# Per-group selectable order of the TensorE matmuls inside each accumulation step, for the gate/up and down projections

A Trainium2 kernel in Tile, reviewed for correctness before it was run.

## The reference

~~~python
import math
import jax, jax.numpy as jnp
from jax import lax
import numpy as np
D_MODEL = 2048
BATCH = 1
SEQ = 256
DEPTH = 1
N_META = 16
BLOCK = 128
LEAD_PAD = BLOCK - N_META
WINDOW = 128
ATT_HEADS = 16
ATT_KV_HEADS = 4
ATT_HEAD_DIM = 64
ATT_GROUP = ATT_HEADS // ATT_KV_HEADS
REL_BUCKETS = 32
REL_MAX_DIST = 128
RET_HEADS = 8
RET_QK_DIM = 128
RET_V_DIM = 256
D_ATT = ATT_HEADS * ATT_HEAD_DIM
D_KV = ATT_KV_HEADS * ATT_HEAD_DIM
D_RQK = RET_HEADS * RET_QK_DIM
D_RV = RET_HEADS * RET_V_DIM
D_FF = -(-8 * D_MODEL // (3 * 256)) * 256
IN_SPLITS = [D_ATT, D_KV, D_KV, D_RQK, D_RQK, D_RV, D_RV, D_MODEL, D_MODEL]
D_IN = sum(IN_SPLITS)
IN_OFFSETS = [int(o) for o in np.cumsum(IN_SPLITS)[:-1]]
NORM_EPS = 1e-5
NEG = -1e30
kernel_name = "hybrid_swa_sink_retention_gated_block"
def rmsnorm(x, gain):
    xf = x.astype(jnp.float32)
    y = xf * lax.rsqrt(jnp.mean(xf * xf, axis=-1, keepdims=True) + NORM_EPS)
    return (y * gain.astype(jnp.float32)).astype(x.dtype)
def t5_bucket(rel):
    n = jnp.maximum(rel, 0)
    max_exact = REL_BUCKETS // 2
    large = max_exact + (jnp.log(jnp.maximum(n, 1).astype(jnp.float32) / max_exact)
                         / math.log(REL_MAX_DIST / max_exact) * (REL_BUCKETS - max_exact)).astype(jnp.int32)
    large = jnp.minimum(large, REL_BUCKETS - 1)
    return jnp.where(n < max_exact, n, large)
def attention_position_terms(rel_bias, n_blocks):
    i = jnp.arange(BLOCK, dtype=jnp.int32)
    j = jnp.arange(2 * BLOCK, dtype=jnp.int32)
    blk = jnp.arange(n_blocks, dtype=jnp.int32)
    q_pos = blk[:, None] * BLOCK + i[None, :]
    k_pos = (blk[:, None] - 1) * BLOCK + j[None, :]
    rel_band = i[:, None] + BLOCK - j[None, :]
    band_valid = ((k_pos[:, None, :] >= BLOCK)
                  & (rel_band[None] >= 0) & (rel_band[None] < WINDOW))
    band_bias = rel_bias[t5_bucket(rel_band)].astype(jnp.float32)
    band_bias = band_bias.transpose(2, 0, 1).reshape(ATT_KV_HEADS, ATT_GROUP, BLOCK, 2 * BLOCK)
    meta_pos = LEAD_PAD + jnp.arange(N_META, dtype=jnp.int32)
    rel_meta = q_pos[:, :, None] - meta_pos[None, None, :]
    meta_valid = rel_meta >= 0
    meta_bias = rel_bias[t5_bucket(rel_meta)].astype(jnp.float32)
    meta_bias = meta_bias.transpose(0, 3, 1, 2).reshape(n_blocks, ATT_KV_HEADS, ATT_GROUP, BLOCK, N_META)
    return band_bias, band_valid, meta_bias, meta_valid
def sliding_window_attention(q, k, v, sinks, band_bias, band_valid, meta_bias, meta_valid):
    B, Lp = q.shape[:2]
    N = Lp // BLOCK
    dtype = q.dtype
    qb = q.reshape(B, N, BLOCK, ATT_KV_HEADS, ATT_GROUP, ATT_HEAD_DIM)
    kb = k.reshape(B, N, BLOCK, ATT_KV_HEADS, ATT_HEAD_DIM)
    vb = v.reshape(B, N, BLOCK, ATT_KV_HEADS, ATT_HEAD_DIM)
    zero = jnp.zeros_like(kb[:, :1])
    k_band = jnp.concatenate([jnp.concatenate([zero, kb[:, :-1]], axis=1), kb], axis=2)
    v_band = jnp.concatenate([jnp.concatenate([zero, vb[:, :-1]], axis=1), vb], axis=2)
    k4 = k.reshape(B, Lp, ATT_KV_HEADS, ATT_HEAD_DIM)
    v4 = v.reshape(B, Lp, ATT_KV_HEADS, ATT_HEAD_DIM)
    k_meta = k4[:, LEAD_PAD:BLOCK]
    v_meta = v4[:, LEAD_PAD:BLOCK]
    scale = ATT_HEAD_DIM ** -0.5
    s_band = jnp.einsum('bnihgd,bnjhd->bnhgij', qb, k_band).astype(jnp.float32) * scale
    s_meta = jnp.einsum('bnihgd,bmhd->bnhgim', qb, k_meta).astype(jnp.float32) * scale
    s_band = jnp.where(band_valid[None, :, None, None], s_band + band_bias, NEG)
    s_meta = jnp.where(meta_valid[None, :, None, None], s_meta + meta_bias[None], NEG)
    sink = sinks.astype(jnp.float32).reshape(1, 1, ATT_KV_HEADS, ATT_GROUP, 1, 1)
    m = jnp.maximum(jnp.maximum(s_band.max(-1, keepdims=True), s_meta.max(-1, keepdims=True)), sink)
    p_band = jnp.exp(s_band - m)
    p_meta = jnp.exp(s_meta - m)
    inv = 1.0 / (p_band.sum(-1, keepdims=True) + p_meta.sum(-1, keepdims=True) + jnp.exp(sink - m))
    o = (jnp.einsum('bnhgij,bnjhd->bnihgd', (p_band * inv).astype(dtype), v_band)
         + jnp.einsum('bnhgim,bmhd->bnihgd', (p_meta * inv).astype(dtype), v_meta))
    return o.reshape(B, Lp, D_ATT)
def rotate_every_two(x):
    x1 = x[..., ::2]
    x2 = x[..., 1::2]
    return jnp.stack([-x2, x1], axis=-1).reshape(x.shape)
def retention(q, k, v, g, valid, pos):
    B, Lp = q.shape[:2]
    N = Lp // BLOCK
    C = BLOCK
    dtype = q.dtype
    f32 = jnp.float32
    q = q.astype(f32).reshape(B, Lp, RET_HEADS, RET_QK_DIM)
    k = k.astype(f32).reshape(B, Lp, RET_HEADS, RET_QK_DIM)
    v = v.astype(f32).reshape(B, Lp, RET_HEADS, RET_V_DIM)
    angle = jnp.repeat(1.0 / (10000.0 ** jnp.linspace(0.0, 1.0, RET_QK_DIM // 2, dtype=f32)), 2)
    theta = pos.astype(f32)[:, None] * angle[None, :]
    sin = jnp.sin(theta)[None, :, None, :]
    cos = jnp.cos(theta)[None, :, None, :]
    q = q * cos + rotate_every_two(q) * sin
    k = (k * cos + rotate_every_two(k) * sin) * (RET_QK_DIM ** -0.5)
    vmask = valid[None, :, None, None]
    k = jnp.where(vmask, k, 0.0)
    v = jnp.where(vmask, v, 0.0)
    log_decay = jnp.log(1.0 - 2.0 ** (-5.0 - jnp.arange(RET_HEADS, dtype=f32)))
    qc = q.reshape(B, N, C, RET_HEADS, RET_QK_DIM)
    kc = k.reshape(B, N, C, RET_HEADS, RET_QK_DIM)
    vc = v.reshape(B, N, C, RET_HEADS, RET_V_DIM)
    idx = jnp.arange(C, dtype=f32)
    diff = idx[:, None] - idx[None, :]
    intra_decay = jnp.where(diff[None] >= 0,
                            jnp.exp(log_decay[:, None, None] * jnp.maximum(diff, 0.0)[None]), 0.0)
    s = jnp.einsum('bnihd,bnjhd->bnhij', qc, kc) * intra_decay
    o_intra = jnp.einsum('bnhij,bnjhe->bnihe', s, vc)
    k_w = kc * jnp.exp((C - 1 - idx)[:, None] * log_decay[None, :])[None, None, :, :, None]
    kv = jnp.einsum('bnjhd,bnjhe->bnhde', k_w, vc)
    chunk_decay = jnp.exp(log_decay * C)[None, :, None, None]
    def step(state, kv_n):
        return chunk_decay * state + kv_n, state
    _, s_before = lax.scan(step, jnp.zeros((B, RET_HEADS, RET_QK_DIM, RET_V_DIM), f32),
                           jnp.moveaxis(kv, 1, 0))
    s_before = jnp.moveaxis(s_before, 0, 1)
    q_w = qc * jnp.exp((idx + 1.0)[:, None] * log_decay[None, :])[None, None, :, :, None]
    o_cross = jnp.einsum('bnihd,bnhde->bnihe', q_w, s_before)
    o = (o_intra + o_cross).reshape(B, Lp, RET_HEADS, RET_V_DIM)
    o = o * lax.rsqrt(jnp.mean(o * o, axis=-1, keepdims=True) + NORM_EPS)
    o = o.reshape(B, Lp, D_RV) * jax.nn.silu(g.astype(f32))
    return o.astype(dtype)
def hybrid_layer(h, norm1, w_in, sinks, w_attn_br, w_ret_br, w_out, norm2, w_gate_up, w_down,
                 band_bias, band_valid, meta_bias, meta_valid, valid, pos):
    xn = rmsnorm(h, norm1)
    u = xn @ w_in
    aq, ak, av, rq, rk, rv, rg, gate_a, gate_r = jnp.split(u, IN_OFFSETS, axis=-1)
    a = sliding_window_attention(aq, ak, av, sinks, band_bias, band_valid, meta_bias, meta_valid) @ w_attn_br
    r = retention(rq, rk, rv, rg, valid, pos) @ w_ret_br
    merged = jax.nn.sigmoid(gate_a) * a + jax.nn.sigmoid(gate_r) * r
    h = h + merged @ w_out
    xn2 = rmsnorm(h, norm2)
    gu = xn2 @ w_gate_up
    g, up = jnp.split(gu, [D_FF], axis=-1)
    return h + (jax.nn.silu(g) * up) @ w_down
def setup_inputs(seed: int = 0) -> dict:
    key = jax.random.key(seed)
    ks = jax.random.split(key, 13)
    f32 = jnp.float32
    nrm = lambda k, shape, s: jax.random.normal(k, shape, f32) * s
    return {
        "x": nrm(ks[0], (BATCH, SEQ, D_MODEL), 1.0),
        "meta_tokens": nrm(ks[1], (N_META, D_MODEL), 1.0),
        "rel_bias": nrm(ks[2], (REL_BUCKETS, ATT_HEADS), 0.5),
        "norm1": 1.0 + nrm(ks[3], (DEPTH, D_MODEL), 0.02),
        "w_in": nrm(ks[4], (DEPTH, D_MODEL, D_IN), D_MODEL ** -0.5),
        "attn_sinks": nrm(ks[5], (DEPTH, ATT_HEADS), 1.0),
        "w_attn_br": nrm(ks[6], (DEPTH, D_ATT, D_MODEL), D_ATT ** -0.5),
        "w_ret_br": nrm(ks[7], (DEPTH, D_RV, D_MODEL), D_RV ** -0.5),
        "w_out": nrm(ks[8], (DEPTH, D_MODEL, D_MODEL), D_MODEL ** -0.5),
        "norm2": 1.0 + nrm(ks[9], (DEPTH, D_MODEL), 0.02),
        "w_gate_up": nrm(ks[10], (DEPTH, D_MODEL, 2 * D_FF), D_MODEL ** -0.5),
        "w_down": nrm(ks[11], (DEPTH, D_FF, D_MODEL), D_FF ** -0.5),
        "norm_f": 1.0 + nrm(ks[12], (D_MODEL,), 0.02),
    }
def reference(x, meta_tokens, rel_bias, norm1, w_in, attn_sinks, w_attn_br, w_ret_br, w_out,
              norm2, w_gate_up, w_down, norm_f):
    B, S, D = x.shape
    Lp = S + BLOCK
    n_blocks = Lp // BLOCK
    lead = jnp.zeros((B, LEAD_PAD, D), x.dtype)
    meta = jnp.broadcast_to(meta_tokens.astype(x.dtype)[None], (B, N_META, D))
    h = jnp.concatenate([lead, meta, x], axis=1)
    pos = jnp.arange(Lp, dtype=jnp.int32) - LEAD_PAD
    valid = pos >= 0
    band_bias, band_valid, meta_bias, meta_valid = attention_position_terms(rel_bias, n_blocks)
    for l in range(DEPTH):
        h = hybrid_layer(h, norm1[l], w_in[l], attn_sinks[l], w_attn_br[l], w_ret_br[l], w_out[l],
                         norm2[l], w_gate_up[l], w_down[l],
                         band_bias, band_valid, meta_bias, meta_valid, valid, pos)
    h = rmsnorm(h, norm_f)
    return h[:, BLOCK:]
_drawn_inputs = setup_inputs
def setup_inputs(seed=0):
    import zlib
    import numpy as np
    out = dict(_drawn_inputs(seed))
    spreads = {}
    factors = {'norm1': 4.002, 'attn_sinks': 64.0, 'norm2': 3.941, 'norm_f': 8.434}
    for name, (base, spread) in spreads.items():
        noise = np.random.default_rng([zlib.crc32(name.encode()), seed]).standard_normal(out[name].shape)
        drawn = base * np.exp(spread * noise) if base else spread * noise
        out[name] = __import__('jax').numpy.asarray(drawn.astype(out[name].dtype))
    for name, factor in factors.items():
        out[name] = (out[name] * factor).astype(out[name].dtype)
    return out
~~~

## The kernel before

This version passed the check below.

~~~python
from collections import deque
from contextlib import ExitStack
import concourse.bass as bass
import concourse.tile as tile
from concourse import mybir
from concourse._compat import with_exitstack
from concourse.masks import make_identity
F32 = mybir.dt.float32
F32R = mybir.dt.float32r
BF16 = mybir.dt.bfloat16
AF = mybir.ActivationFunctionType
ALU = mybir.AluOpType
D = 2048
S = 256
NM = 16
T = NM + S
KD = D // 128
D_FF = 5632
KF = D_FF // 128
EPS = 1e-5
NEG = -1e30
AQ, AK, RQ, RK, RV, RG, GA, GR = 0, 1024, 1536, 2560, 3584, 5632, 7680, 9728
NREL = 400
SWAP = [i ^ 1 for i in range(32)]
class Group:
    def __init__(self, w, cols, kt, kind, rhs, evac, n=S, split=False, before=None, after=None):
        self.w, self.cols, self.kt, self.kind, self.rhs, self.evac = w, cols, kt, kind, rhs, evac
        self.n, self.split, self.before, self.after = n, split, before, after
        self.raw = {}
        self.parts = {}
        self.ps = [None, None]
@with_exitstack
def hybrid_block_kernel(ctx: ExitStack, tc: tile.TileContext, x, meta, rel_bias, norm1, w_in, sinks,
                        w_attn_br, w_ret_br, w_out, norm2, w_gate_up, w_down, norm_f,
                        c_rot, c_dec, c_hot, out):
    nc = tc.nc
    x, out = x[0], out[0]
    w_in, w_attn_br, w_ret_br = w_in[0], w_attn_br[0], w_ret_br[0]
    w_out, w_gate_up, w_down = w_out[0], w_gate_up[0], w_down[0]
    def open_pool(name, bufs, side="left", space=None):
        st = ExitStack()
        kw = {"space": space} if space is not None else {"side": side}
        return st, st.enter_context(tc.tile_pool(name=name, bufs=bufs, **kw))
    const = ctx.enter_context(tc.tile_pool(name="const", bufs=1))
    wraw = ctx.enter_context(tc.tile_pool(name="wraw", bufs=3))
    wsp = ctx.enter_context(tc.tile_pool(name="wsp", bufs=4))
    ev = ctx.enter_context(tc.tile_pool(name="ev", bufs=2))
    dram = ctx.enter_context(tc.tile_pool(name="dram", bufs=1, space=bass.MemoryType.DRAM))
    psm = ctx.enter_context(tc.tile_pool(name="psm", bufs=3, space=bass.MemoryType.PSUM))
    psa = ctx.enter_context(tc.tile_pool(name="psa", bufs=2, space=bass.MemoryType.PSUM))
    def aux():
        return psa.tile([128, 512], F32, name="aux")
    mm = nc.tensor.matmul
    ident = const.tile([128, 128], F32, name="ident")
    make_identity(nc, ident)
    ones = const.tile([128, 128], F32, name="ones")
    nc.gpsimd.memset(ones, 1.0)
    mhalf = const.tile([128, 8], F32, name="mhalf")
    nc.gpsimd.memset(mhalf, -0.5)
    early = const.tile([128, 1], F32, name="early")
    nc.scalar.activation(out=early, in_=ones[:, 0:1], func=AF.Square)
    gain1 = const.tile([128, KD], F32, name="gain1")
    gain2 = const.tile([128, KD], F32, name="gain2")
    sink = const.tile([128, 16], F32, name="sink")
    r1 = const.tile([128, T], F32, name="r1")
    r8 = const.tile([128, S], F32, name="r8")
    def twice(t):
        return t.unsqueeze(1).broadcast_to([128, 2, t.shape[-1]])
    ss1 = const.tile([128, 3, 4], F32, name="ss1")
    ms1 = const.tile([128, 4], F32, name="ms1")
    def load(g, c):
        raw = wraw.tile([128, 4, 512], F32, name="raw")
        rows = g.w[c * 512:(c + 1) * 512, :].rearrange("(k p) n -> p k n", p=128)
        c0, c1 = g.cols
        if c1 == c0 + 256 and not (g is groups[0] and c == 0):
            nc.sync.dma_start(out=raw, in_=rows[:, :, c0:c0 + 512])
        else:
            if c == 0 and g is groups[0]:
                load_x_half(0)
            nc.sync.dma_start(out=raw[:, :, 0:256], in_=rows[:, :, c0:c0 + 256])
            if c == 0 and g is groups[0]:
                load_x_half(1)
            nc.sync.dma_start(out=raw[:, :, 256:512], in_=rows[:, :, c1:c1 + 256])
        g.raw[c] = raw
    def split(g, c, half):
        raw = g.raw[c]
        if g.kind == "w":
            src, shape = raw[:, :, half * 256:(half + 1) * 256], [128, 4, 256]
        else:
            src, shape = raw[:, 2 * half:2 * half + 2, :], [128, 2, 512]
        hi = wsp.tile(shape, F32R, name="hi")
        lo = wsp.tile(shape, F32R, name="lo")
        n = 2 if g is groups[0] and c == 0 else 1
        for i in range(n):
            j = slice(i * shape[1] // n, (i + 1) * shape[1] // n)
            g.last_split = nc.scalar.copy(out=hi[:, j], in_=src[:, j])
            nc.vector.tensor_tensor(out=lo[:, j], in0=src[:, j], in1=hi[:, j].bitcast(F32), op=ALU.subtract)
        g.parts[c, half] = hi, lo
    def multiply(g, c, half, toks=(0, 1)):
        hi, lo = g.parts[c, half]
        nk = g.kt
        if g.kind == "w":
            if c == 0:
                g.ps[half] = psm.tile([128, 2, 512], F32, name="ps")
            ps = g.ps[half]
            for k in range(4):
                kt = 4 * c + k
                first, last = kt == 0, kt == nk - 1
                xhi, xlo, xhl = g.rhs(kt)
                for ct in range(2):
                    wh, wl = hi[:, k, ct * 128:(ct + 1) * 128], lo[:, k, ct * 128:(ct + 1) * 128]
                    if g.split:
                        full = ps[:, ct, :].rearrange("p (a n) -> p a n", a=2)
                        if last:
                            mm(out=ps[:, ct, 0:S], lhsT=wl, rhs=xhi, start=False, stop=False)
                            mm(out=full, lhsT=wh, rhs=xhl, start=False, stop=True)
                        else:
                            mm(out=full, lhsT=wh, rhs=xhl, start=first, stop=False)
                            mm(out=ps[:, ct, 0:S], lhsT=wl, rhs=xhi, start=False, stop=False)
                    else:
                        o = ps[:, ct, 0:g.n]
                        mm(out=o, lhsT=wh, rhs=xhi, start=first, stop=False)
                        mm(out=o, lhsT=wh, rhs=xlo, start=False, stop=False)
                        mm(out=o, lhsT=wl, rhs=xhi, start=False, stop=last)
        else:
            if c == 0 and half == 0:
                g.ps[0] = psm.tile([128, 2, 512], F32, name="ps")
                g.ps[1] = psm.tile([128, 2, 512], F32, name="ps") if g is groups[-1] else g.ps[0]
            for k in range(2):
                kt = 4 * c + 2 * half + k
                xhi, xlo, _ = g.rhs(kt)
                for t in toks:
                    tok = slice(t * 128, (t + 1) * 128)
                    o = g.ps[t][:, t, :]
                    mm(out=o, lhsT=xlo[:, tok], rhs=hi[:, k, :], start=kt == 0, stop=False)
                    mm(out=o, lhsT=xhi[:, tok], rhs=lo[:, k, :], start=False, stop=False)
                    mm(out=o, lhsT=xhi[:, tok], rhs=hi[:, k, :], start=False, stop=kt == nk - 1)
    side = deque()
    def pump(n):
        while n > 0 and side:
            try:
                next(side[0])
                n -= 1
            except StopIteration:
                side.popleft()
    def drain():
        while side:
            pump(1)
    xn_st, xnp = open_pool("xn", 1)
    xn = xnp.tile([128, KD, 2, T], F32R, name="xn")
    a_st, a_pool = open_pool("a", 1, "right")
    a_hl = a_pool.tile([128, 8, 2, S], F32R, name="a_hl")
    xs_st, xs = open_pool("xs", 1, "right")
    xt = xs.tile([128, 2, D], F32, name="xt")
    mt = xs.tile([NM, D], F32, name="mt")
    g_sb = xs.tile([16, 2, 128], F32, name="g_sb")
    hot = xs.tile([32, NREL], F32, name="hot")
    rb = xs.tile([32, 16], F32, name="rb")
    tb = xs.tile([16, NREL], F32, name="tb")
    rot = xs.tile([128, 2, T], F32, name="rot")
    tbd = dram.tile([16, NREL], F32, name="tbd")
    nc.scalar.dma_start(out=g_sb[:, 0, :], in_=norm1.rearrange("o (k p) -> (o k) p", p=128))
    def load_x(q):
        sl = slice(q * 512, (q + 1) * 512)
        if q > 0:
            nc.sync.dma_start(out=xt[:, :, sl], in_=x[:, sl].rearrange("(t p) n -> p t n", p=128))
            nc.sync.dma_start(out=mt[:, sl], in_=meta[:, sl])
    def load_x_half(i):
        sl = slice(i * 256, (i + 1) * 256)
        nc.sync.dma_start(out=xt[:, :, sl], in_=x[:, sl].rearrange("(t p) n -> p t n", p=128))
        nc.sync.dma_start(out=mt[:, sl], in_=meta[:, sl])
    nc.scalar.dma_start(out=g_sb[:, 1, :], in_=norm2.rearrange("o (k p) -> (o k) p", p=128))
    def gains(i, dst):
        p = aux()
        nc.tensor.transpose(out=p[:, 0:16], in_=g_sb[:, i, :], identity=ident[0:16, 0:16])
        nc.vector.tensor_copy(out=dst, in_=p[:, 0:16])
    def split_t(p, dst, gain):
        nc.scalar.activation(out=dst[:, 0, :], in_=p, func=AF.Copy, scale=gain)
        nc.vector.scalar_tensor_tensor(out=dst[:, 1, :], in0=p, scalar=gain, in1=dst[:, 0, :].bitcast(F32),
                                       op0=ALU.mult, op1=ALU.subtract)
    sq = xs.tile([128, 512], F32, name="sq")
    def norm_chunk(q):
        if q == 0:
            gains(0, gain1)
        for k in range(4):
            kt = 4 * q + k
            sl = slice(kt * 128, (kt + 1) * 128)
            p = aux()
            nc.tensor.transpose(out=p[:, 0:NM], in_=mt[:, sl], identity=ident[0:NM, 0:NM])
            for t in range(2):
                nc.tensor.transpose(out=p[:, NM + 128 * t:NM + 128 * (t + 1)], in_=xt[:, t, sl], identity=ident)
            split_t(p[:, 0:T], xn[:, kt], gain1[:, kt:kt + 1])
    def squares(q):
        sl = slice(q * 512, (q + 1) * 512)
        for t in range(2):
            nc.scalar.activation(out=sq, in_=xt[:, t, sl], func=AF.Square, accum_out=ss1[:, t, q:q + 1])
        nc.scalar.activation(out=sq[0:NM], in_=mt[:, sl], func=AF.Square, accum_out=ss1[0:NM, 2, q:q + 1])
    def bcast_rstd(pieces, dst):
        p = aux()
        end = 0
        for col, np_, o in pieces:
            dg = ev.tile([128, 128], F32, name="dg")
            nc.vector.tensor_scalar(out=dg[0:np_, 0:np_], in0=ident[0:np_, 0:np_], scalar1=col, scalar2=None,
                                    op0=ALU.mult)
            mm(out=p[:, o:o + np_], lhsT=ones[0:np_, :], rhs=dg[0:np_, 0:np_], start=True, stop=True)
            end = max(end, o + np_)
        nc.vector.tensor_copy(out=dst, in_=p[:, 0:end])
    def rstd(dst, ssq, n, width):
        nc.vector.tensor_scalar(out=dst, in0=ssq, scalar1=1.0 / n, scalar2=EPS, op0=ALU.mult, op1=ALU.add)
        nc.gpsimd.tensor_tensor(out=dst, in0=dst, in1=mhalf[0:dst.shape[0], 0:width], op=ALU.pow)
    def norm_end():
        nc.vector.tensor_reduce(out=ms1[:, 0:2], in_=ss1[:, 0:2, :], axis=mybir.AxisListType.X, op=ALU.add)
        nc.vector.tensor_reduce(out=ms1[0:NM, 2:3], in_=ss1[0:NM, 2:3, :], axis=mybir.AxisListType.X, op=ALU.add)
        rstd(ms1[:, 0:2], ms1[:, 0:2], D, 2)
        rstd(ms1[0:NM, 2:3], ms1[0:NM, 2:3], D, 1)
        bcast_rstd([(ms1[0:NM, 2:3], NM, 0), (ms1[:, 0:1], 128, NM), (ms1[:, 1:2], 128, NM + 128)], r1)
        nc.vector.tensor_scalar(out=r8, in0=r1[:, NM:T], scalar1=0.125, scalar2=None, op0=ALU.mult)
        gains(1, gain2)
    c_state = {}
    def bias_table():
        nc.gpsimd.dma_start(out=hot, in_=c_hot)
        nc.gpsimd.dma_start(out=rb, in_=rel_bias)
        nc.gpsimd.dma_start(out=sink, in_=sinks[0].partition_broadcast(128))
        nc.gpsimd.dma_start(out=rot, in_=c_rot)
        p = aux()
        mm(out=p[0:16, 0:NREL], lhsT=rb, rhs=hot, start=True, stop=True)
        nc.vector.tensor_copy(out=tb, in_=p[0:16, 0:NREL])
        nc.gpsimd.dma_start(out=tbd, in_=tb)
    def open_attention():
        st, cp = open_pool("att", 1, "right")
        c_state.update(st=st, cp=cp)
        c_state["kk"] = cp.tile([128, 4, T], F32, name="kk")
        c_state["v"] = cp.tile([128, 2, S], F32, name="v_att")
        vm = c_state["vm"] = cp.tile([128, 2, 4, 2, 64], F32, name="vm_att")
        nc.gpsimd.memset(vm, 0.0)
        c_state["pk"] = [cp.tile([128, 4, 32], F32, name=f"pk{i}") for i in range(2)]
        for t in c_state["pk"]:
            nc.gpsimd.memset(t, 0.0)
    def load_bias(g):
        b = c_state["cp"].tile([128, 4, 416], F32, name="bias", bufs=2)
        for o, n in ((0, 144), (144, T)):
            src = tbd[4 * g:4 * g + 4, :]
            ap = bass.AP(tensor=src.tensor, offset=src.offset, ap=[[1, 128], [NREL, 4], [1, n]])
            nc.gpsimd.dma_start(out=b[:, :, o:o + n], in_=ap)
        for lo, step, base in ((0, 1, -127), (144, 1, -127), (272, -1, 126)):
            nc.gpsimd.affine_select(out=b[:, :, lo:lo + 128], in_=b[:, :, lo:lo + 128],
                                    pattern=[[0, 4], [step, 128]], compare_op=ALU.is_ge, fill=NEG,
                                    base=base, channel_multiplier=step)
        c_state["bias", g] = b
    def evac_akv(i, ps):
        t = c_state["cp"].tile([128, 2, T], F32, name="kv_raw")
        nc.vector.tensor_tensor(out=t[:, :, ::-1], in0=ps[:, :, 0:T], in1=twice(r1), op=ALU.mult)
        if i == 0:
            kv = c_state["kk"].rearrange("p (c h) t -> p c h t", h=2)
            nc.scalar.copy(out=kv[0:64, :, 0, :], in_=t[0:64])
            nc.vector.tensor_copy(out=kv[64:128, :, 0, :], in_=t[0:64])
            nc.scalar.copy(out=kv[64:128, :, 1, :], in_=t[64:128])
            nc.vector.tensor_copy(out=kv[0:64, :, 1, :], in_=t[64:128])
        else:
            p = aux()
            for b in range(2):
                for c in range(2):
                    nc.tensor.transpose(out=p[:, b * 256 + c * 128:b * 256 + (c + 1) * 128],
                                        in_=t[:, c, 128 * b:128 * (b + 1)], identity=ident)
            nc.scalar.copy(out=c_state["v"].rearrange("p b n -> p (b n)"), in_=p)
            p = aux()
            for c in range(2):
                m = c_state["pk"][c]
                nc.vector.tensor_copy(out=m[:, :, 0:NM],
                                      in_=t[:, c, S:T].unsqueeze(1).broadcast_to([128, 4, NM]))
                nc.tensor.transpose(out=p[:, c * 128:(c + 1) * 128], in_=m.rearrange("p a n -> p (a n)"),
                                    identity=ident)
            for jp in range(2):
                for b in range(2):
                    r = slice(32 * (2 * jp + b), 32 * (2 * jp + b) + NM)
                    nc.vector.tensor_copy(out=c_state["vm"][r, b, :, jp, :],
                                          in_=p[r, 0:S].rearrange("p (g d) -> p g d", d=64))
    def before_aq(i):
        c_state["q", i] = c_state["cp"].tile([128, 4, S], F32, name="qt", bufs=2)
        load_bias(2 * i)
        load_bias(2 * i + 1)
    def evac_aq(gi):
        def f(i, ps):
            nc.vector.tensor_tensor(out=c_state["q", gi][:, 2 * i:2 * i + 2, :], in0=ps[:, :, 0:S],
                                    in1=twice(r8), op=ALU.mult)
        return f
    BLK = ((0, 0, 144, 128), (1, 144, T, 0))
    def attention(g):
        cp, kk, v, vm = c_state["cp"], c_state["kk"], c_state["v"], c_state["vm"]
        q, bias = c_state["q", g // 2], c_state["bias", g]
        a_sb = cp.tile([128, 2, S], F32, name="a_sb", bufs=1)
        for pr in range(2):
            inv = cp.tile([128, 2, 2], F32, name="inv", bufs=2)
            probs = []
            pk = c_state["pk"][pr]
            for jp in range(2):
                jj = 2 * pr + jp
                h = 4 * g + jj
                hl = (h % 8) // 2
                rows = slice(64 * (h % 2), 64 * (h % 2) + 64)
                s = aux()
                for b, o, n, k0 in BLK:
                    mm(out=s[:, o:o + n], lhsT=q[rows, hl, 128 * b:128 * (b + 1)], rhs=kk[rows, g, k0:T],
                       start=True, stop=True)
                sp = cp.tile([128, 2, T], F32, name="sp", bufs=2)
                mx = cp.tile([128, 4], F32, name="mx", bufs=4)
                for b, o, n, _ in BLK:
                    nc.vector.tensor_tensor_reduce(out=sp[:, b, T - n:T], in0=s[:, o:o + n], in1=bias[:, jj, o:o + n],
                                                   scale=1.0, scalar=NEG, op0=ALU.add, op1=ALU.max,
                                                   accum_out=mx[:, b:b + 1])
                neg = cp.tile([128, 2], F32, name="neg", bufs=4)
                nc.vector.tensor_scalar(out=neg, in0=mx[:, 0:2], scalar1=sink[:, h:h + 1], scalar2=-1.0,
                                        op0=ALU.max, op1=ALU.mult)
                pb = cp.tile([128, 2, T], F32, name="pb", bufs=3)
                den = cp.tile([128, 4], F32, name="den", bufs=4)
                for b, o, n, _ in BLK:
                    nc.scalar.activation(out=pb[:, b, T - n:T], in_=sp[:, b, T - n:T], func=AF.Exp,
                                         bias=neg[:, b:b + 1], accum_out=den[:, b:b + 1])
                nc.scalar.activation(out=den[:, 2:4], in_=neg, func=AF.Exp, bias=sink[:, h:h + 1])
                nc.vector.tensor_tensor(out=den[:, 0:2], in0=den[:, 0:2], in1=den[:, 2:4], op=ALU.add)
                nc.vector.reciprocal(out=inv[:, :, jp], in_=den[:, 0:2])
                nc.gpsimd.tensor_copy(out=pk[:, 2 * jp:2 * jp + 2, 0:NM], in_=pb[:, :, S:T])
                probs.append(pb)
                yield
            pm = cp.tile([128, 128], F32, name="pm", bufs=2)
            p = aux()
            nc.tensor.transpose(out=p[:, 0:128], in_=pk.rearrange("p a n -> p (a n)"), identity=ident)
            nc.scalar.copy(out=pm, in_=p[:, 0:128])
            pts = []
            for jp in range(2):
                p = aux()
                for i, (b, o) in enumerate(((0, 128), (1, 0), (1, 128))):
                    nc.tensor.transpose(out=p[:, 128 * i:128 * (i + 1)], in_=probs[jp][:, b, o:o + 128],
                                        identity=ident)
                pt = cp.tile([128, 384], F32, name="pt", bufs=3)
                if jp == 0:
                    nc.scalar.copy(out=pt, in_=p[:, 0:384])
                else:
                    nc.vector.tensor_copy(out=pt, in_=p[:, 0:384])
                pts.append(pt)
            yield
            o_ps = aux()
            todo = []
            vc = slice(g * 64, g * 64 + 64)
            for b in range(2):
                todo.append((o_ps[:, b * 128:(b + 1) * 128], pm, vm[:, b, g].rearrange("p j d -> p (j d)")))
                for jp in range(2):
                    dst = o_ps[:, b * 128 + jp * 64:b * 128 + jp * 64 + 64]
                    if b == 0:
                        todo.append((dst, pts[jp][:, 0:128], v[:, 1, vc]))
                    else:
                        todo.append((dst, pts[jp][:, 128:256], v[:, 0, vc]))
                        todo.append((dst, pts[jp][:, 256:384], v[:, 1, vc]))
            for i, (dst, l, r) in enumerate(todo):
                mm(out=dst, lhsT=l, rhs=r, start=i == 0, stop=i == len(todo) - 1)
            nc.vector.tensor_tensor(
                out=a_sb[:, :, 128 * pr:128 * (pr + 1)].rearrange("p b (j d) -> p b j d", d=64),
                in0=o_ps[:, 0:256].rearrange("p (b j d) -> p b j d", b=2, d=64),
                in1=inv.unsqueeze(3).broadcast_to([128, 2, 2, 64]), op=ALU.mult)
            yield
        p = aux()
        for c in range(2):
            for b in range(2):
                nc.tensor.transpose(out=p[:, c * 256 + b * 128:c * 256 + (b + 1) * 128],
                                    in_=a_sb[:, b, c * 128:(c + 1) * 128], identity=ident)
        pv = p.rearrange("p (c t) -> p c t", c=2)
        hi = a_hl[:, 2 * g:2 * g + 2, 0, :]
        nc.scalar.copy(out=hi, in_=pv)
        nc.vector.tensor_tensor(out=a_hl[:, 2 * g:2 * g + 2, 1, :], in0=pv, in1=hi.bitcast(F32), op=ALU.subtract)
        yield
    r_state = {}
    def open_retention():
        r_state["sg_st"], r_state["sgp"] = open_pool("sg", 4)
        st, dp = open_pool("ret", 1)
        r_state.update(st=st, dp=dp)
        dec = dp.tile([128, 8, T], F32, name="dec")
        nc.gpsimd.dma_start(out=dec, in_=c_dec)
        r_state.update(dec=dec)
        for name, i in (("cos", 0), ("sin", 1)):
            t = dp.tile([128, T], F32, name=name)
            nc.vector.tensor_tensor(out=t, in0=rot[:, i, :], in1=r1, op=ALU.mult)
            r_state[name] = t
    def evac_rot(name, i4, off):
        n = T - off
        def before():
            r_state[name, i4] = r_state["dp"].tile([128, 4, n], F32, name=name)
        def f(i, ps):
            dst = r_state[name, i4][:, 2 * i:2 * i + 2, :]
            sh = r_state["dp"].tile([128, 2, n], F32, name="sh", bufs=2)
            nc.vector.stream_shuffle(out=sh, in_=ps[:, :, 0:n], mask=SWAP)
            nc.vector.tensor_tensor(out=dst, in0=ps[:, :, 0:n], in1=twice(r_state["cos"][:, off:T]), op=ALU.mult)
            nc.gpsimd.tensor_tensor(out=sh, in0=sh, in1=twice(r_state["sin"][:, off:T]), op=ALU.mult)
            nc.vector.tensor_tensor(out=dst, in0=dst, in1=sh, op=ALU.add)
        return before, f
    def evac_rv(gi):
        def f(i, ps):
            t = r_state["rp"].tile([128, 2, T], F32, name="vt", bufs=2)
            nc.vector.tensor_tensor(out=t, in0=ps[:, :, 0:T], in1=twice(r1), op=ALU.mult)
            r_state["v", gi, i] = t
        return f
    def retention(gi):
        rp, dec, r_hl = r_state["rp"], r_state["dec"], r_state["r_hl"]
        kT, qT = r_state["rk", gi // 2], r_state["rq", gi // 2]
        h0 = 2 * gi
        l0 = h0 % 4
        vl = rp.tile([NM, 2, 256], F32, name="vl")
        p = aux()
        for hd in range(2):
            for c in range(2):
                nc.tensor.transpose(out=p[0:NM, hd * 256 + c * 128:hd * 256 + (c + 1) * 128],
                                    in_=r_state["v", gi, hd][:, c, S:T], identity=ident)
        nc.scalar.copy(out=vl.rearrange("p a n -> p (a n)"), in_=p[0:NM, :])
        yield
        oT = rp.tile([128, 2, 2, S], F32, name="oT")
        sqs = []
        for hd in range(2):
            h = h0 + hd
            t = r_state["v", gi, hd]
            p = aux()
            for b in range(2):
                for c in range(2):
                    nc.tensor.transpose(out=p[:, b * 256 + c * 128:b * 256 + (c + 1) * 128],
                                        in_=t[:, c, 128 * b:128 * (b + 1)], identity=ident)
            v = rp.tile([128, 512], F32, name="v", bufs=2)
            nc.scalar.copy(out=v, in_=p)
            p = aux()
            k, q = kT[:, l0 + hd, :], qT[:, l0 + hd, :]
            mm(out=p[:, 0:256], lhsT=k[:, 0:128], rhs=q, start=True, stop=True)
            mm(out=p[:, 256:400], lhsT=k[:, 128:256], rhs=q[:, 112:S], start=True, stop=True)
            mm(out=p[0:NM, 400:416], lhsT=k[:, 256:T], rhs=q[:, 240:S], start=True, stop=True)
            sb = rp.tile([128, 416], F32, name="sb", bufs=2)
            nc.vector.tensor_tensor(out=sb[:, 0:256], in0=p[:, 0:256], in1=dec[:, h, NM:T], op=ALU.mult)
            nc.vector.tensor_tensor(out=sb[:, 256:400], in0=p[:, 256:400], in1=dec[:, h, 0:144], op=ALU.mult)
            nc.vector.tensor_tensor(out=sb[0:NM, 400:416], in0=p[0:NM, 400:416], in1=dec[0:NM, h, 0:NM], op=ALU.mult)
            yield
            p = aux()
            pv = p.rearrange("p (c t) -> p c t", c=2)
            for c in range(2):
                e = slice(c * 128, (c + 1) * 128)
                mm(out=pv[:, c, 0:S], lhsT=v[:, e], rhs=sb[:, 0:256], start=c == 0, stop=False)
                mm(out=pv[:, c, 112:S], lhsT=v[:, 256 + c * 128:256 + (c + 1) * 128], rhs=sb[:, 256:400],
                   start=False, stop=False)
                mm(out=pv[:, c, 240:S], lhsT=vl[:, hd, e], rhs=sb[0:NM, 400:416], start=False, stop=c == 1)
            sq = rp.tile([128, 2, S], F32, name="sq", bufs=2)
            nc.scalar.copy(out=oT[:, hd], in_=pv)
            nc.scalar.activation(out=sq, in_=pv, func=AF.Square)
            nc.gpsimd.tensor_tensor(out=sq[:, 0], in0=sq[:, 0], in1=sq[:, 1], op=ALU.add)
            sqs.append(sq)
            yield
        p = aux()
        for hd in range(2):
            for b in range(2):
                mm(out=p[:, 2 * hd + b:2 * hd + b + 1], lhsT=sqs[hd][:, 0, b * 128:(b + 1) * 128],
                   rhs=ones[:, 0:1], start=hd + b == 0, stop=hd + b == 2)
        ss = rp.tile([128, 4], F32, name="ss", bufs=2)
        rstd(ss, p[:, 0:4], 256, 4)
        dg = rp.tile([128, 4, 128], F32, name="dg")
        for i in range(4):
            nc.vector.tensor_scalar(out=dg[:, i, :], in0=ident, scalar1=ss[:, i:i + 1], scalar2=None, op0=ALU.mult)
        yield
        p = aux()
        mm(out=p, lhsT=ones, rhs=dg.rearrange("p a n -> p (a n)"), start=True, stop=True)
        for hd in range(2):
            g = r_state["g", gi, hd]
            nc.vector.tensor_tensor(out=g, in0=twice(p[:, 256 * hd:256 * (hd + 1)]), in1=g, op=ALU.mult)
        yield
        for hd in range(2):
            k = 4 * gi + 2 * hd
            rf = oT[:, hd]
            nc.vector.tensor_tensor(out=rf, in0=rf, in1=r_state["g", gi, hd], op=ALU.mult)
            nc.scalar.copy(out=r_hl[:, k:k + 2, 0, :], in_=rf)
            nc.vector.tensor_tensor(out=r_hl[:, k:k + 2, 1, :], in0=rf, in1=r_hl[:, k:k + 2, 0, :].bitcast(F32),
                                    op=ALU.subtract)
            yield
    def summed(ps, scale=None):
        t = ev.tile([128, 2, S], F32, name="t", bufs=3)
        nc.scalar.copy(out=t, in_=ps[:, :, S:2 * S])
        nc.vector.tensor_tensor(out=t, in0=ps[:, :, 0:S], in1=t, op=ALU.add)
        if scale is not None:
            nc.vector.tensor_tensor(out=t, in0=t, in1=scale, op=ALU.mult)
        return t
    rs = twice(r1[:, NM:T])
    def evac_rg(gi):
        def f(i, ps):
            t = summed(ps, rs)
            g = r_state["sgp"].tile([128, 2, S], F32, name="sg")
            nc.scalar.activation(out=g, in_=t, func=AF.Silu)
            r_state["g", gi, i] = g
        return f
    m_state = {}
    def evac_gate(name):
        def f(i, ps):
            t = summed(ps, rs)
            g = r_state["sgp"].tile([128, 2, S], F32, name="sg")
            nc.scalar.activation(out=g, in_=t, func=AF.Sigmoid)
            m_state[name, i] = g
        return f
    def evac_a(i, ps):
        t = summed(ps)
        g = m_state["ga", i]
        nc.vector.tensor_tensor(out=g, in0=g, in1=t, op=ALU.mult)
    def evac_r(gi):
        def f(i, ps):
            t = summed(ps, m_state["gr", i])
            nc.vector.tensor_tensor(out=t, in0=t, in1=m_state["ga", i], op=ALU.add)
            k = 4 * gi + 2 * i
            m = m_state["m"]
            nc.scalar.copy(out=m[:, k:k + 2, 0, :], in_=t)
            nc.vector.tensor_tensor(out=m[:, k:k + 2, 1, :], in0=t, in1=m[:, k:k + 2, 0, :].bitcast(F32),
                                    op=ALU.subtract)
        return f
    h_state = {}
    def evac_out(gi):
        def f(i, ps):
            h, ss, hn = h_state["h"], h_state["ss"], h_state["hn"]
            sl = slice(gi * 512, (gi + 1) * 512)
            nc.vector.tensor_tensor(out=h[:, :, sl], in0=ps, in1=h[:, :, sl], op=ALU.add)
            for q in range(2):
                p = aux()
                for k in range(2):
                    kt = 4 * gi + 2 * q + k
                    for t in range(2):
                        nc.tensor.transpose(out=p[:, k * 256 + t * 128:k * 256 + (t + 1) * 128],
                                            in_=h[:, t, kt * 128:(kt + 1) * 128], identity=ident)
                for k in range(2):
                    kt = 4 * gi + 2 * q + k
                    split_t(p[:, k * 256:(k + 1) * 256], hn[:, kt], gain2[:, kt:kt + 1])
            for t in range(2):
                j = ev.tile([128, 512], BF16, name="junk", bufs=1)
                nc.scalar.activation(out=j, in_=h[:, t, sl], func=AF.Square, accum_out=ss[:, t, gi:gi + 1])
        return f
    def norm2_end():
        ms = const.tile([128, 2], F32, name="ms2")
        nc.vector.tensor_reduce(out=ms, in_=h_state["ss"], axis=mybir.AxisListType.X, op=ALU.add)
        rstd(ms, ms, D, 2)
        bcast_rstd([(ms[:, 0:1], 128, 0), (ms[:, 1:2], 128, 128)], r8)
    def evac_gu(gi):
        def f(i, ps):
            t = summed(ps, twice(r8))
            if i == 0:
                nc.scalar.activation(out=t, in_=t, func=AF.Silu)
                h_state["g"] = t
                return
            nc.vector.tensor_tensor(out=t, in0=t, in1=h_state["g"], op=ALU.mult)
            ff = h_state["ff"]
            nc.scalar.copy(out=ff[:, 2 * gi:2 * gi + 2, 0, :], in_=t)
            nc.vector.tensor_tensor(out=ff[:, 2 * gi:2 * gi + 2, 1, :], in0=t,
                                    in1=ff[:, 2 * gi:2 * gi + 2, 0, :].bitcast(F32), op=ALU.subtract)
        return f
    def evac_down(gi):
        def f(i, ps):
            h, ss, nf = h_state["h"], h_state["ss"], h_state["nf"]
            sl = slice(gi * 512, (gi + 1) * 512)
            for t in ((0, 1) if i is None else (i,)):
                nc.vector.tensor_tensor(out=h[:, t, sl], in0=ps[:, t, :], in1=h[:, t, sl], op=ALU.add)
                j = ev.tile([128, 512], BF16, name="junk", bufs=1)
                nc.scalar.activation(out=j, in_=h[:, t, sl], func=AF.Square, accum_out=ss[:, t, gi:gi + 1])
                if gi == 3:
                    finish(t)
                else:
                    nc.vector.tensor_tensor(out=h[:, t, sl], in0=h[:, t, sl], in1=nf[:, sl], op=ALU.mult)
            if gi == 2:
                begin_finish()
        return f
    def begin_finish():
        part = h_state["part"] = const.tile([128, 2], F32, name="part")
        nc.vector.tensor_reduce(out=part, in_=h_state["ss"][:, :, 0:3], axis=mybir.AxisListType.X, op=ALU.add)
        nc.vector.tensor_scalar(out=part, in0=part, scalar1=D * EPS, scalar2=None, op0=ALU.add)
    def finish(t):
        h, ss, nf = h_state["h"], h_state["ss"], h_state["nf"]
        ms = const.tile([128, 1], F32, name=f"ms_end{t}")
        nc.vector.tensor_scalar(out=ms, in0=ss[:, t, 3:4], scalar1=h_state["part"][:, t:t + 1], scalar2=1.0 / D,
                                op0=ALU.add, op1=ALU.mult)
        nc.gpsimd.tensor_tensor(out=ms, in0=ms, in1=mhalf[:, 0:1], op=ALU.pow)
        for q in (0, 1, 2, 3):
            sl = slice(q * 512, (q + 1) * 512)
            if q == 0:
                nc.vector.tensor_scalar(out=h[:, t, sl], in0=h[:, t, sl], scalar1=ms, scalar2=None, op0=ALU.mult)
            elif q == 3:
                nc.vector.scalar_tensor_tensor(out=h[:, t, sl], in0=h[:, t, sl], scalar=ms, in1=nf[:, sl],
                                               op0=ALU.mult, op1=ALU.mult)
            else:
                nc.scalar.activation(out=h[:, t, sl], in_=h[:, t, sl], func=AF.Copy, scale=ms)
            (nc.sync if q in (0, 3) else nc.scalar).dma_start(out=out[t * 128:(t + 1) * 128, sl], in_=h[:, t, sl])
    xrhs = lambda off: (lambda kt: (xn[:, kt, 0, off:T], xn[:, kt, 1, off:T], xn[:, kt, :, off:T]))
    plain = lambda t: (lambda kt: (t[:, kt, 0, :], t[:, kt, 1, :], t[:, kt, :, :]))
    def gin(col, evac, n=S, split=False, before=None, after=None):
        return Group(w_in, (col, col + 256), KD, "w", xrhs(T - n), evac, n, split, before, after)
    groups = []
    groups.append(gin(AK, evac_akv, n=T, before=open_attention))
    for i in range(2):
        groups.append(gin(AQ + 512 * i, evac_aq(i), before=lambda i=i: before_aq(i),
                          after=lambda i=i: side.extend((attention(2 * i), attention(2 * i + 1)))))
    def open_rp():
        drain()
        c_state["st"].close()
        r_state["r_st"], p = open_pool("r_hl", 1, "right")
        r_state["r_hl"] = p.tile([128, 16, 2, S], F32R, name="r_hl")
        r_state["rp_st"], r_state["rp"] = open_pool("rp", 1)
    def close_rp():
        drain()
        r_state["rp_st"].close()
        r_state["st"].close()
        m_state["st"], p = open_pool("mg", 1, "right")
        m_state["m"] = p.tile([128, KD, 2, S], F32R, name="m")
    for i4 in range(2):
        for name, col, off in (("rk", RK, 0), ("rq", RQ, NM)):
            b, f = evac_rot(name, i4, off)
            groups.append(gin(col + 512 * i4, f, n=T - off, before=b))
        for gi in (2 * i4, 2 * i4 + 1):
            groups.append(gin(RG + 512 * gi, evac_rg(gi), split=True))
            groups.append(gin(RV + 512 * gi, evac_rv(gi), n=T, before=open_rp if gi == 0 else None,
                              after=lambda gi=gi: side.append(retention(gi))))
    for i in range(4):
        groups.append(gin(GA + 512 * i, evac_gate("ga"), split=True))
        groups.append(gin(GR + 512 * i, evac_gate("gr"), split=True))
        groups.append(Group(w_attn_br, (512 * i, 512 * i + 256), 8, "w", plain(a_hl), evac_a, split=True))
        groups.append(Group(w_ret_br, (512 * i, 512 * i + 256), KD, "w",
                            lambda kt: plain(r_state["r_hl"])(kt), evac_r(i), split=True,
                            before=close_rp if i == 0 else None))
    def open_h():
        r_state["sg_st"].close()
        xn_st.close()
        h_state["h_st"], p = open_pool("h", 1)
        h = h_state["h"] = p.tile([128, 2, D], F32, name="h")
        h_state["ss"] = p.tile([128, 2, 4], F32, name="ss2")
        for i in range(4):
            nc.scalar.dma_start(out=h[:, :, i * 512:(i + 1) * 512],
                                in_=x[:, i * 512:(i + 1) * 512].rearrange("(t p) n -> p t n", p=128))
        h_state["n_st"], p = open_pool("hn", 1)
        h_state["hn"] = p.tile([128, KD, 2, S], F32R, name="hn")
    for i in range(4):
        groups.append(Group(w_out, (512 * i, 512 * i + 256), KD, "x", lambda kt: plain(m_state["m"])(kt), evac_out(i),
                            before=open_h if i == 0 else None))
    def open_ff():
        norm2_end()
        m_state["st"].close()
        r_state["r_st"].close()
        a_st.close()
        h_state["ff_st"], p = open_pool("ff", 1, "right")
        h_state["ff"] = p.tile([128, KF, 2, S], F32R, name="ff")
    for i in range(22):
        groups.append(Group(w_gate_up, (256 * i, D_FF + 256 * i), KD, "w", lambda kt: plain(h_state["hn"])(kt),
                            evac_gu(i), split=True, before=open_ff if i == 0 else None))
    def before_down():
        h_state["n_st"].close()
        h_state["nf_st"], p = open_pool("nf", 1)
        nf = h_state["nf"] = p.tile([128, D], F32, name="nf")
        nc.gpsimd.dma_start(out=nf, in_=norm_f.partition_broadcast(128))
    for i in range(4):
        groups.append(Group(w_down, (512 * i, 512 * i + 256), KF, "x", lambda kt: plain(h_state["ff"])(kt),
                            evac_down(i), before=before_down if i == 0 else None))
    units = [(g, c, half) for g in groups for c in range(g.kt // 4) for half in range(2)]
    loaded = split_to = 0
    def ahead(n_load, n_split):
        nonlocal loaded, split_to
        while loaded < min(n_load, len(units)):
            g, c, half = units[loaded]
            if loaded < 8 and half == 0:
                load_x(c)
            if half == 0:
                load(g, c)
            loaded += 1
        while split_to < min(n_split, len(units)):
            split(*units[split_to])
            split_to += 1
    for i, (g, c, half) in enumerate(units):
        if i == 0:
            ahead(4, 0)
            norm_chunk(0)
        if i < 8 and half == 0:
            ahead(i + 5, i + 2)
            if i < 6:
                norm_chunk(i // 2 + 1)
            if i > 0:
                with tc.issue_after(g.last_split.ins):
                    squares(i // 2 - 1)
        if i == 4:
            bias_table()
        if i == 6:
            squares(3)
            norm_end()
            open_retention()
            xs_st.close()
            groups[0].before()
        ahead(i + 5, i + 3)
        if i > 6 and c == 0 and half == 0 and g.before:
            g.before()
        if i >= len(units) - 4:
            if i == len(units) - 1:
                with tc.manual_schedule(engines={mybir.EngineType.PE}):
                    for t in range(2):
                        for u in units[-4:]:
                            multiply(*u, toks=(t,))
                for t in range(2):
                    g.evac(t, g.ps[t])
            continue
        multiply(g, c, half)
        if c == g.kt // 4 - 1:
            if g.kind == "w":
                g.evac(half, g.ps[half])
            elif half == 1:
                g.evac(None, g.ps[0])
            if half == 1 and g.after:
                g.after()
        pump(2 if i < 64 else 1)
    h_state["ff_st"].close()
    h_state["nf_st"].close()
    h_state["h_st"].close()
def _tables():
    import numpy as np
    f = np.float32
    angle = np.repeat(f(1.0) / np.power(f(10000.0), np.linspace(0.0, 1.0, 64, dtype=f)), 2).astype(f)
    theta = (np.arange(T, dtype=f)[None, :] * angle[:, None]).astype(f).astype(np.float64)
    sign = np.where(np.arange(128) % 2 == 0, -1.0, 1.0)[:, None]
    rot = np.stack([np.cos(theta), sign * np.sin(theta)], axis=1).astype(f)
    gamma = 1.0 - 2.0 ** (-5.0 - np.arange(8, dtype=np.float64))
    diff = np.arange(T)[None, None, :] - np.arange(128)[:, None, None]
    dec = np.where(diff >= 0, np.exp(np.log(gamma)[None, :, None] * np.maximum(diff, 0)), 0.0) * 128.0 ** -0.5
    n = np.maximum(np.arange(NREL) - 127, 0)
    big = 16 + (np.log(np.maximum(n, 1).astype(f) / f(16)) / f(np.log(8.0)) * f(16)).astype(np.int32)
    bucket = np.where(n < 16, n, np.minimum(big, 31))
    hot = (bucket[None, :] == np.arange(32)[:, None]).astype(f)
    return {"rot": rot, "dec": dec.astype(f), "hot": hot}
_INS = ['x', 'meta_tokens', 'rel_bias', 'norm1', 'w_in', 'attn_sinks', 'w_attn_br', 'w_ret_br', 'w_out',
        'norm2', 'w_gate_up', 'w_down', 'norm_f']
_OUTS = [((1, 256, 2048), 'float32')]
def kernel(**inputs):
    import numpy as _np
    import concourse.bacc as _bacc
    import concourse.tile as _tile
    from concourse import mybir as _mybir
    from concourse.bass_utils import run_bass_kernel_spmd as _run
    nc = _bacc.Bacc("TRN2", target_bir_lowering=False, num_devices=1)
    arrays, args = {}, []
    given = {name: _np.ascontiguousarray(inputs[name]) for name in _INS}
    given.update(_tables())
    for name, a in given.items():
        a = _np.ascontiguousarray(a)
        arrays[f"in_{name}_dram"] = a
        args.append(nc.dram_tensor(f"in_{name}_dram", a.shape, _mybir.dt.from_np(a.dtype), kind="ExternalInput").ap())
    for i, (shape, dtype) in enumerate(_OUTS):
        dt = _mybir.dt.from_np(_np.dtype(dtype))
        args.append(nc.dram_tensor(f"out_{i}_dram", shape, dt, kind="ExternalOutput").ap())
    with _tile.TileContext(nc, schedule_with_timeline_sim=True) as tc:
        hybrid_block_kernel(tc, *args)
    r = _run(nc, [arrays], core_ids=[0])
    got = tuple(r.results[0][f"out_{i}_dram"] for i in range(len(_OUTS)))
    return got[0]
~~~

## The change

Each k-step of a projection issues several matmuls: the high and low halves of weights and activations, over two PSUM banks. The change gives every `Group` an `order` field and lets `multiply` issue those matmuls in one of four sequences, so that neighbouring matmuls share an operand or alternate banks in different ways. The 22 gate/up groups cycle through the four orders and the four down groups use orders 1, 2, 3 and 0. The sums are the same in every order: the opening and closing matmuls of each bank still carry `start` and `stop`.

~~~diff
--- before.py
+++ after.py
@@ -25,8 +25,9 @@
 class Group:
     def __init__(self, w, cols, kt, kind, rhs, evac, n=S, split=False, before=None, after=None):
         self.w, self.cols, self.kt, self.kind, self.rhs, self.evac = w, cols, kt, kind, rhs, evac
         self.n, self.split, self.before, self.after = n, split, before, after
+        self.order = 0
         self.raw = {}
         self.parts = {}
         self.ps = [None, None]
 @with_exitstack
@@ -106,19 +107,30 @@
             for k in range(4):
                 kt = 4 * c + k
                 first, last = kt == 0, kt == nk - 1
                 xhi, xlo, xhl = g.rhs(kt)
-                for ct in range(2):
-                    wh, wl = hi[:, k, ct * 128:(ct + 1) * 128], lo[:, k, ct * 128:(ct + 1) * 128]
-                    if g.split:
-                        full = ps[:, ct, :].rearrange("p (a n) -> p a n", a=2)
-                        if last:
-                            mm(out=ps[:, ct, 0:S], lhsT=wl, rhs=xhi, start=False, stop=False)
-                            mm(out=full, lhsT=wh, rhs=xhl, start=False, stop=True)
-                        else:
-                            mm(out=full, lhsT=wh, rhs=xhl, start=first, stop=False)
-                            mm(out=ps[:, ct, 0:S], lhsT=wl, rhs=xhi, start=False, stop=False)
+                def both(ct):
+                    full = ps[:, ct, :].rearrange("p (a n) -> p a n", a=2)
+                    return lambda start, stop: mm(out=full, lhsT=hi[:, k, ct * 128:(ct + 1) * 128], rhs=xhl,
+                                                  start=start, stop=stop)
+                def rest(ct):
+                    return lambda start, stop: mm(out=ps[:, ct, 0:S], lhsT=lo[:, k, ct * 128:(ct + 1) * 128], rhs=xhi,
+                                                  start=start, stop=stop)
+                if g.split:
+                    b0, r0, b1, r1_ = both(0), rest(0), both(1), rest(1)
+                    if first or last or g.order == 0:
+                        order = [b0, r0, b1, r1_] if not last else [r0, b0, r1_, b1]
+                    elif g.order == 1:
+                        order = [b0, b1, r0, r1_]
+                    elif g.order == 2:
+                        order = [b0, r1_, b1, r0]
                     else:
+                        order = [b0, r0, r1_, b1] if k % 2 == 0 else [b1, r1_, r0, b0]
+                    for f in order:
+                        f(first and f in (b0, b1), last and f in (b0, b1))
+                else:
+                    for ct in range(2):
+                        wh, wl = hi[:, k, ct * 128:(ct + 1) * 128], lo[:, k, ct * 128:(ct + 1) * 128]
                         o = ps[:, ct, 0:g.n]
                         mm(out=o, lhsT=wh, rhs=xhi, start=first, stop=False)
                         mm(out=o, lhsT=wh, rhs=xlo, start=False, stop=False)
                         mm(out=o, lhsT=wl, rhs=xhi, start=False, stop=last)
@@ -128,14 +140,20 @@
                 g.ps[1] = psm.tile([128, 2, 512], F32, name="ps") if g is groups[-1] else g.ps[0]
             for k in range(2):
                 kt = 4 * c + 2 * half + k
                 xhi, xlo, _ = g.rhs(kt)
-                for t in toks:
-                    tok = slice(t * 128, (t + 1) * 128)
-                    o = g.ps[t][:, t, :]
-                    mm(out=o, lhsT=xlo[:, tok], rhs=hi[:, k, :], start=kt == 0, stop=False)
-                    mm(out=o, lhsT=xhi[:, tok], rhs=lo[:, k, :], start=False, stop=False)
-                    mm(out=o, lhsT=xhi[:, tok], rhs=hi[:, k, :], start=False, stop=kt == nk - 1)
+                terms = [(xlo, hi), (xhi, lo), (xhi, hi)]
+                if g.order == 2:
+                    terms = [(xhi, lo), (xhi, hi), (xlo, hi)]
+                todo = [(t, a, w) for t in toks for a, w in terms]
+                if g.order == 1:
+                    todo = [(t, a, w) for a, w in terms for t in toks]
+                elif g.order == 3:
+                    todo = [(t, a, w) for t in toks for a, w in (terms if t == 0 else terms[::-1])]
+                for n, (t, a, w) in enumerate(todo):
+                    mine = [m for m, u in enumerate(todo) if u[0] == t]
+                    mm(out=g.ps[t][:, t, :], lhsT=a[:, t * 128:(t + 1) * 128], rhs=w[:, k, :],
+                       start=kt == 0 and n == mine[0], stop=kt == nk - 1 and n == mine[-1])
     side = deque()
     def pump(n):
         while n > 0 and side:
             try:
@@ -649,8 +667,12 @@
         nc.gpsimd.dma_start(out=nf, in_=norm_f.partition_broadcast(128))
     for i in range(4):
         groups.append(Group(w_down, (512 * i, 512 * i + 256), KF, "x", lambda kt: plain(h_state["ff"])(kt),
                             evac_down(i), before=before_down if i == 0 else None))
+    for i, g in enumerate(groups[-26:-4]):
+        g.order = i % 4
+    for i, g in enumerate(groups[-4:]):
+        g.order = (1, 2, 3, 0)[i]
     units = [(g, c, half) for g in groups for c in range(g.kt // 4) for half in range(2)]
     loaded = split_to = 0
     def ahead(n_load, n_split):
         nonlocal loaded, split_to
~~~

## The check

The check is the build for the chip, then a run in the instruction-level simulator with its race detector on. The run must end, and the outputs must be finite and agree with the reference within bounds. The ways it can end:

A. it passes
B. a data race: two accesses to the same memory (SBUF, PSUM or DRAM) that nothing orders, a PSUM bank conflict among them
C. a semaphore race: a wait that different increments can meet, or an increment or clear that is not ordered with a wait and can change what the wait sees
D. deadlock or hang: instructions wait on each other for ever, whether the build finds the cycle, the simulator stops, or the run times out
E. NaN or inf turns up in an output or on the way
F. wrong values: finite, but they differ from the reference by more than the check allows
G. a read of memory that was never written or still holds another tile's data, or an access out of bounds
H. the build refuses the kernel: no space, an operand or instruction that the hardware rules do not allow, or a check of the builder such as low-precision accumulation
I. the chip stops the program with an error

## The review, before the run

The change touches only the order of PE instructions and the `start`/`stop` flags. Loads, splits, tile allocation and evacuation are unchanged.

**PSUM start flags, kind "w", split.**
- A `ps` tile is `[128, 2, 512]` F32, so `ct` 0 and 1 are two separate 2 KiB banks. By the Trainium skill's PSUM page, a starting matmul clears the written-bits of its whole bank in the quadrants it writes, so within each bank's accumulation it must be the first one and the only starting one.
- At `kt == 0` the branch `if first or last or g.order == 0` forces `[b0, r0, b1, r1_]`. `f(first and f in (b0, b1), ...)` gives `start` to `b0` and `b1` only. Each covers all 512 columns of its bank before `r0` or `r1_` adds to columns 0:256.
- The reordered sequences therefore run only for 0 < kt < 15, when all bits are set. Each holds all four matmuls exactly once: `[b0, b1, r0, r1_]`, `[b0, r1_, b1, r0]`, and the two order-3 variants.
- At `kt == 15` the order is `[r0, b0, r1_, b1]`, with `stop` on `b0` and `b1`, as before. A `stop` is the last write of its bank.
- Earlier split groups (RG, GA, GR, `w_attn_br`, `w_ret_br`) keep `order = 0` and the old sequence. `w_attn_br` has `kt = 8`, and `nk = g.kt` handles it.

**PSUM start flags, kind "x".**
- `mine` lists the positions in `todo` that belong to token block `t`. `start` falls on `mine[0]` at `kt == 0`, and `stop` on `mine[-1]` at the last kt.
- Order 1: `mine` is [0,2,4] for t=0 and [1,3,5] for t=1. The blocks interleave, but `g.ps[t][:, t, :]` is bank `t`, so neither start clears the other's bits.
- Order 2: positions [0,1,2] and [3,4,5], with `(xhi, lo)` first.
- Order 3: t=1 runs `terms[::-1]`, so its first entry `(xhi, hi)` takes the start. All three products appear once per block.
- The last group gets order 0. With `toks=(t,)` the tail yields three entries, and `stop` lands on the third. These are the same matmuls as before under `manual_schedule`.

**Group selection.** 22 gate/up plus 4 down make 26, so `groups[-26:-4]` and `groups[-4:]` are exact. `w_out` stays at 0.

**Python scoping.**
- The lambdas capture `k`, `xhi`, `xhl`, `hi`, `lo` and `ps`, but all are called within the same k iteration. `full` is local to each `both(ct)`.
- `f in (b0, b1)` compares distinct function objects.
- `r1_` avoids hiding `r1`. The new loops rebind outer `i` and `g`, but the main loop rebinds both and no closure reads them late.

**Reads, slots and hazards.**
- `hi` and `lo` (`wsp`, 4 buffers) and `raw` (3) are allocated by `split` and `load`, which do not change. Both halves are needed by the unit in any order, so no new slot cycle arises.
- The last reader of `hi` or `lo` may differ, but a release depends on every accessor.
- The first write of each `ps` tile is still in code order. PSUM use is 3×2 + 2 = 8 banks, as before.
- Evacuation (`summed`, `evac_down`) reads after every write to the bank. No reader enters a bank in the middle of its group.

**Operands.** `w[:, k, :]` is `[128, 512]`, `a[:, t*128:(t+1)*128]` is `[128, 128]`, and the rhs `xhl` is `[128, 2, 256]` against `full`. All match the old slices.

**Numerics.** The same products accumulate in fp32 in another order, so differences are at rounding level.

The place that deserves the least trust is the rewritten flag logic in the "x" branch, where `start` is chosen by position. Worked out for all four orders, it gives one start and one stop per bank. The remaining risk is a different schedule bringing out something latent.

Chances: A 95%, B 1%, C 0.5%, D 1%, E 0.3%, F 1%, G 0.5%, H 0.6%, I 0.1%.

Forecast: A

## The result

The version passed the check. It also gave the right result on a Trainium2 chip.

## Which parts matter

Each of these was run through the same check:

- the change without its part at lines 110 to 121 (from `for ct in range(2):`) of the kernel before: passed the check
- the change without its part at lines 132 to 137 (from `for t in toks:`) of the kernel before: passed the check

## Why

The matmul order is free to change only if four things hold in every PSUM bank of the reordered groups. The starting matmul must be first there, the stop must be on the last matmul there, every product must be issued once, and the evacuation must come after the last product. The code keeps all four.

**Split projections, first k-tile.** `ps` is `[128, 2, 512]` F32, so `ct` 0 and `ct` 1 are two banks. At `kt == 0` the test `if first or last or g.order == 0:` forces `[b0, r0, b1, r1_]`. `f(first and f in (b0, b1), ...)` starts only `b0` and `b1`, and each writes all 512 columns of its bank.

Without `first` in that test, order 2, `[b0, r1_, b1, r0]`, would issue `r1_` into bank 1 before `b1` starts it. The start would then overwrite that low-half product. Order 3 at `k == 0`, `[b0, r0, r1_, b1]`, has the same shape. Order 1 would not, because both starts precede `r0` and `r1_`. These variants were not run, and whether losing one small product would exceed the bounds is not shown.

**Split projections, middle and end.** For the 14 middle k-tiles every sequence names `b0`, `r0`, `b1`, `r1_` once each, with no start or stop. All of them add to bits already set, so their order affects only rounding. At the last k-tile the sequence is `[r0, b0, r1_, b1]`, so the `stop` of each bank is on its last write. Without `last` in the test, order 1 would issue `r0` after the stop on `b0` (not run).

**Down projection.** Here flags are chosen by position: `start=kt == 0 and n == mine[0]` and `stop=kt == nk - 1 and n == mine[-1]`.
- Order 1 interleaves the token blocks, giving `mine` [0, 2, 4] and [1, 3, 5].
- Order 2 opens each block with `(xhi, lo)`.
- Order 3 reverses the terms of block 1, which then opens with `(xhi, hi)` and closes with `(xlo, hi)`.

Each block gets one start on its own first matmul. Block `t` writes `g.ps[t][:, t, :]`, its own bank, so one block's start cannot clear the other's bits.

A start tied to the term `(xlo, hi)` would have broken orders 2 and 3. In order 3, block 1 would have started on its third matmul at `kt == 0` and on a chip dropped the `(xhi, hi)` and `(xhi, lo)` products (not run). A start on `n == 0` alone would have left block 1 with no start at all wherever `todo` holds both blocks (not run).

**Tail.** The last four units run under `manual_schedule` with `toks=(t,)`. The last group has order 0, so `todo` is the old three terms and `mine` is [0, 1, 2]. The other three down groups never see a single-block `toks`.

**Selection and slots.** There are 22 gate/up groups and 4 down groups, so `groups[-26:-4]` and `groups[-4:]` reach exactly those. Every other group keeps `self.order = 0`, which gives the old sequence. `load`, `split` and the `psm` allocation are untouched and the first write of each `ps` tile is still in code order, so slots are taken in the old order, and a slot's release waits for all its readers whichever comes last.

**The runs.** The full change passed. It also passed with the split-projection part put back, and with the down-projection part put back. Neither half therefore relies on the other.

The evidence does not separate the four orders, does not show how far rounding moved, and gives no timing.

## On a chip

The Trainium skill's page "PSUM — Partial Sum Buffer" says that a wrong start flag on the chip gives wrong numbers and no error, so a simulator pass leaves open whether its written-bits act exactly as the chip's do. Here a Trainium2 run also gave the right result, which shows that the flags give the right result there for the inputs run; nothing shown tells whether the new orders are faster.

## The review in hindsight

The forecast was right. The deciding step was the trace of start flags per bank: "The reordered sequences therefore run only for 0 < kt < 15, when all bits are set." That turned four sequences into a question of rounding alone.

The second deciding step worked through the positions for orders 1 and 2 and the term that takes the start in order 3, and found one start and one stop for each token block. It also noted that order 1 interleaves two open groups but in different banks, so that neither start clears the other's bits.

The review named the positional flags of the down projection as the place deserving the least trust, and worked them through instead of leaving them as a doubt. It counted the 26 groups against the slices and checked the late binding of the lambdas.

## What to carry to other kernels

When matmuls of an accumulation are reordered, list for each PSUM bank which matmul comes first and which last in every order, and check that the start is on that first one, on no later one of the group, and writes every quadrant that the later matmuls write. Tie the flags to position within the bank, or fix the order at the first and last k-step; both are done here and both passed. Before interleaving two open accumulations, check whether they share a bank and quadrant, since a start clears the bits of its whole bank in the quadrants it writes.
